# A change to a kernel

A Trainium2 kernel in raw Bass. Each change is traced through the code before it is run; then its result is given, and at the end why.

## The inputs

From the reference program:

~~~python
D_MODEL = 1024
BATCH = 1
SEQ = 128
DEPTH = 2
DEC_BATCH = 1
DEC_SEQ = 512
PAST_LEN = 128
GRID_W = 64
ROPE_BASE = 10000.0
NORM_EPS = 1e-6
NEG_INF = -1e30
QBLOCK = 128
N_BRANCH = 4
BRANCH_W = 256
RET_H = 4
RET_DK = 64
RET_DV = 64
RET_CHUNK = 128
WIN_HQ = 4
WIN_HKV = 2
WIN_HD = 64
WINDOW = 128
WIN_BLOCK = 128
DIFF_H = 4
DIFF_D = 32
DIFF_DV = 2 * DIFF_D
MLA_H = 4
MLA_NOPE = 64
MLA_ROPE = 32
MLA_V = 64
MLA_QRANK = 256
MLA_KVRANK = 128
D_FF = 2816
CONV_W = 3
IN_SPLITS = (RET_H * RET_DK, RET_H * RET_DK, RET_H * RET_DV, RET_H * RET_DV, WIN_HQ * WIN_HD, WIN_HKV * WIN_HD, WIN_HKV * WIN_HD, DIFF_H * 2 * DIFF_D, DIFF_H * 2 * DIFF_D, DIFF_H * DIFF_DV, MLA_QRANK, MLA_KVRANK, MLA_ROPE)
IN_WIDTH = sum(IN_SPLITS)
kernel_name = 'hybrid_diffusion_step'
~~~

The reference program's inputs, by name, type and shape:

~~~text
x_prompt: float32 [1, 128, 1024]
x_sample: float32 [1, 512, 1024]
state_ret: float32 [1, 2, 2, 4, 64, 64]
cache_win_k: float32 [1, 2, 128, 2, 64]
cache_win_v: float32 [1, 2, 128, 2, 64]
cache_diff_k: float32 [1, 2, 128, 4, 64]
cache_diff_v: float32 [1, 2, 128, 4, 64]
cache_mla_ckv: float32 [1, 2, 128, 128]
cache_mla_krope: float32 [1, 2, 128, 32]
c: float32 [1, 1024]
c_ctx: float32 [1024]
w_mod: float32 [2, 1024, 6144]
b_mod: float32 [2, 6144]
g_mix: float32 [2, 1024]
w_in: float32 [2, 1024, 2720]
ret_decay: float32 [2, 2, 4]
win_sink: float32 [2, 4]
diff_lambda: float32 [2, 4, 32]
g_diff: float32 [2, 64]
g_mla_q: float32 [2, 256]
w_mla_uq: float32 [2, 256, 384]
g_mla_kv: float32 [2, 128]
w_mla_ukv: float32 [2, 128, 512]
w_branch: float32 [2, 4, 256, 1024]
w_gate: float32 [2, 1024, 4096]
b_gate: float32 [2, 4096]
w_out: float32 [2, 1024, 1024]
g_ffn: float32 [2, 1024]
w_up: float32 [2, 1024, 5632]
b_up: float32 [2, 5632]
w_conv: float32 [2, 3, 5632]
b_conv: float32 [2, 5632]
w_down: float32 [2, 2816, 1024]
g_final: float32 [1024]
~~~

## The kernel

This version passes the check below. Parts that the changes do not touch are left out, as marked.

~~~python
import math
from contextlib import ExitStack
import numpy as np
import concourse.bass as bass
from concourse import mybir
F32 = mybir.dt.float32
F32R = mybir.dt.float32r
ACT = mybir.ActivationFunctionType
ALU = mybir.AluOpType
AX = mybir.AxisListType
P = 128
D = 1024
KD = D // P
DEPTH = 2
CTX = 128
LAT = 512
TOK = CTX + LAT
T = TOK // P
NL = LAT // P
HALF = TOK // 2
# ... lines 21 to 26 left out
FFT = D_FF // P
BW = 256
# ... lines 29 to 31 left out
BANK = 512
# ... lines 33 to 36 left out
G_COLS = [(0, 512), (512, 512), (1024, 512), (1536, 512), (2048, 512), (2560, 160)]
Z_BASE = (0, 5, 0, 0, 5, 2)
# ... lines 39 to 55 left out
    at, where = 0, {}
# ... lines 57 to 109 left out
HEADS = [(br, t, h) for br in (1, 2, 3) for t in range(T) for h in range(4)]
PROBS = {1: 4, 2: 6, 3: 4}
MAPS = []
for a, (br, t, h) in enumerate(HEADS):
    MAPS += [(a, c) for c in range(2 if br == 2 else 1)]
FIRST_MAP = [next(m for m, (b, _) in enumerate(MAPS) if b == a) for a in range(len(HEADS))]
N_MAPS, N_HEADS = len(MAPS), len(HEADS)
EARLY = 10
def fill_order(br):
    n, at = br - 1, 8 + 5 * (br - 1)
# ... lines 120 to 137 left out
for br in (1, 2, 3):
    FILLS += ([("gate", 16)] if br == 2 else []) + [item for step in FILL[br] for item in step]
def last_use(br, mp):
    return next(i for i, step in enumerate(FILL[br]) if ("gate", 16 * (br - 1) + 4 * mp + 3) in step)
ROUND_AT = {1: (8, 15)}
for br in (2, 3):
# ... lines 144 to 152 left out
def key_blocks(br, t):
    if br == 1:
        return [b for b, _ in window_blocks(t)]
    return [0] if t == 0 else list(range(1, T + 1))
def build(nc, a, outs):
# ... lines 158 to 160 left out
    with ctx:
        slab = nc.alloc_sbuf_tensor("slab", [P, (nc.sbuf_usable_end - 1344) // 4], F32)
        top = [1536]
        def at(name, shape, dtype=F32, offset=None):
            size = int(np.prod(shape[1:])) * 4
            if offset is None:
                offset = top[0]
                top[0] += (size + 31) // 32 * 32
            assert offset + size <= nc.sbuf_usable_end - 64, (name, offset + size)
            return nc.alloc_sbuf_tensor_at(name, shape, dtype, offset=offset)
# ... lines 171 to 173 left out
        w_hi = [at(f"w_hi{i}", [P, 2048], F32R) for i in range(WS)]
# ... lines 175 to 183 stand in the diff
        scl = at("scl", [P, 2, KD, 2])
# ... lines 185 to 193 left out
        dsum = at("dsum", [P, 4])
# ... lines 195 to 201 stand in the diff
        stat = at("stat", [P, 7, 8])
        eps_c = at("eps_c", [P, 1])
        token = at("token", [P, 1])
        BASE = (top[0] + 31) // 32 * 32
        Z0, Z1, TMP, PR, PTR, OR, FM, OTR = (BASE + b for b in (0, 10240, 20480, 26624, 36864, 41984, 47104, 69632))
# ... lines 207 to 215 left out
        post = at("post", [P, T, BW], offset=TMP)
        decay_f = at("decay_f", [P, 4, P], offset=TMP)
        decay_b = at("decay_b", [P, 4, P], offset=TMP + 2048)
# ... lines 219 to 224 stand in the diff
        dmask = at("dmask", [P, 4, P], offset=FM + 10240)
        qdec = at("qdec", [P, 4, P], offset=FM + 12288)
# ... lines 227 to 231 left out
        wq_t, wk_t = at("wq_t", [P, 2, TOK], offset=FM), at("wk_t", [P, 2, KEYS], offset=FM + 5120)
# ... lines 233 to 239 stand in the diff
        dlam = at("dlam", [P, 4, 32], offset=OTR + 19968)
        mod_row = at("mod_row", [P, 2, 256], offset=OTR + 17920)
# ... lines 242 to 266 left out
        ident = c("ident")
        ps = ctx.enter_context(nc.psum_tensor("ps", [P, 8 * BANK], F32))
        def state_of(r, n):
            return state0[:, r] if n == (0, NL - 1)[r] else states[:, r, n]
        def bank(b, lo=0, hi=BANK):
            return ps[:, b * BANK + lo:b * BANK + hi]
        def mod_col(i):
            return (7 if i >= 8 else 1 + 2 * (i % 2)) * BANK
        def mod_t_col(i):
            return 5 * BANK if i < 8 else 7 * BANK + 256
        def tok2(b):
# ... lines 278 to 284 stand in the diff
        raw_loaded = [Signal(f"raw_loaded{i}", loaded_count(max(range(i, N_UNITS, RAW)))) for i in range(RAW)]
# ... lines 286 to 293 left out
        vec_t, vec_done = Signal("vectors_transposed"), Signal("vectors_ready")
# ... lines 295 to 300 left out
        z_mm, z_done = Signal("in_product", 6 * T), Signal("z_ready", 6 * T)
# ... lines 302 to 304 left out
        b_mm, b_read, acc_sum = Signal("branch_chunk_product", 48), Signal("branch_chunk_gated", 48), Signal("gated_sum", 32)
        cache_out = Signal("cache_written", 16 * 10)
# ... lines 307 to 309 left out
        kd_done, u_mm = Signal("keys_decayed", T), Signal("state_products", T)
# ... lines 311 to 327 stand in the diff
        out_mm, x_out = Signal("out_product", 8), Signal("x_after_mixers", 8)
# ... lines 329 to 335 left out
        vstep, vstart = Signal("vector_step"), Signal("vector_start")
        def counts(li):
            def now(sig, k):
                assert k > 0
# ... lines 340 to 350 stand in the diff
# ... lines 351 to 362 left out
        def values(br, b, h):
            if br == 1:
                c0 = 64 * (h // 2)
                return z[0][:, b, 384 + c0:448 + c0] if b < T else cache[:, 128 + c0:192 + c0]
            if br == 2:
                return z[1][:, b, 64 * h:64 * h + 64] if b < T else cache[:, 512 + 64 * h:576 + 64 * h]
# ... lines 369 to 374 stand in the diff
                if runs and runs[-1][1] + runs[-1][2] == b * P and (i * P) % BANK:
# ... lines 376 to 379 left out
        LAG = 2
        STEPS = 4 * T + LAG + 2
        def prob(m):
            br = HEADS[MAPS[m][0]][0]
            q = (m - FIRST_MAP[4 * T * (br - 1)]) % PROBS[br]
            return probs[:, q, :] if q < 4 else probs_x[:, q - 4, :]
# ... lines 386 to 390 left out
        def bank7_left(item):
            kind, q = item
# ... lines 393 to 399 stand in the diff
            if kind == "in":
                (c0, n), half = G_COLS[i[0]], i[1]
# ... lines 402 to 406 left out
            if kind == "gate":
                c0 = i[0] * D + i[1] * 256
# ... lines 409 to 426 left out
        def raw_released(u):
            kind, i, split = UNITS[u]
            if split:
# ... lines 430 to 436 stand in the diff
# ... lines 437 to 443 left out
        def _(sp):
            sp.dma_start(const[:], a["const"]).then_inc(start_loaded.sem, 16)
            sp.dma_start(crow[0:8, :], a["c_ctx"].rearrange("(k p) -> k p", p=P)).then_inc(start_loaded.sem, 16)
# ... lines 447 to 455 stand in the diff
                    sp.dma_start(dst, src).then_inc(small.sem, 16)
                sp.wait_ge(raw_free.sem, now(raw_free, 1))
# ... lines 458 to 460 left out
                load(rows[56:64, 0, :], vec("g_ffn"))
                load(rows[64:96, 0, :], vec("b_gate"))
# ... lines 463 to 475 stand in the diff
# ... lines 476 to 496 left out
            for t in range(T):
                sp.wait_ge(y_done.sem, t + 1)
                dst = y_prompt.rearrange("b p d -> p b d") if t == 0 else y_sample[:, (t - 1) * P:t * P, :].rearrange("b p d -> p b d")
                sp.dma_start(dst, y_tm[:, t:t + 1, :]).then_inc(y_out.sem, 16)
            sp.wait_ge(y_out.sem, 16 * T)
# ... lines 502 to 508 stand in the diff
# ... lines 509 to 515 left out
        def _(pe):
# ... lines 517 to 526 left out
# ... lines 527 to 533 stand in the diff
# ... lines 534 to 575 left out
                def in_product(g):
                    n, base = G_COLS[g][1], Z_BASE[g]
                    for half in range(2):
# ... lines 579 to 581 left out
                        for k4, t in steps:
# ... lines 583 to 593 left out
                            if k == KD - 1:
# ... lines 595 to 604 stand in the diff
# ... lines 605 to 610 left out
                def branch_chunk(q):
# ... lines 612 to 618 stand in the diff
# ... lines 619 to 623 left out
                def attention(br):
                    head0 = 4 * T * (br - 1)
                    for i in range(STEPS):
# ... lines 627 to 649 left out
# ... lines 650 to 659 stand in the diff
                                pe.wait_ge(pt_done.sem, now(pt_done, a_))
                            for j in range(len(key_blocks(br, HEADS[a_][1]))):
                                last = tr(bank(pt_bank(br, a_), j * P, j * P + P), prob(m)[:, j * P:(j + 1) * P], ident)
# ... lines 663 to 683 stand in the diff
# ... lines 684 to 747 left out
# ... lines 748 to 754 stand in the diff
                        pe.wait_ge(ot_done.sem, now(ot_done, r))
                    b = (4, 0, 2)[r]
                    for t in range(T + (r == 2)):
                        if r == 2:
                            src = z[0][:, t, 256:384] if t < T else cache[:, 0:128]
                        else:
                            src = z[0][:, t, r * P:(r + 1) * P]
# ... lines 762 to 766 left out
# ... lines 767 to 782 stand in the diff
                    b = (4, 0, 2, 4)[r]
                    for t in range(T + (r >= 2)):
                        src = z[0][:, t, r * P:(r + 1) * P] if t < T else cache[:, 256 + (r - 2) * P:256 + (r - 1) * P]
# ... lines 786 to 791 left out
                pe.wait_ge(pt_done.sem, now(pt_done, 8 * T))
                n_item = [0]
# ... lines 794 to 806 stand in the diff
                        last = tr(bank(b, t * P, t * P + P), z[1][:, t, 256 + r * P:256 + (r + 1) * P], ident)
                    last.then_inc(mla_mm.sem, 1)
# ... lines 809 to 811 left out
                last.then_inc(mla_mm.sem, 1)
                b = slot()
# ... lines 814 to 819 stand in the diff
                    pe.wait_ge(mla_done.sem, now(mla_done, 2))
# ... lines 821 to 831 left out
                for t in range(T + 1):
                    b = slot()
# ... lines 834 to 845 stand in the diff
                    for t in range(T):
# ... lines 847 to 852 stand in the diff
                    w_hl = split_unit("gate", (3, m // 2))
                    s4 = 4 * (m % 2)
# ... lines 855 to 860 left out
                def branch_tile(m):
# ... lines 862 to 878 stand in the diff
# ... lines 879 to 969 left out
        def _(sc):
            act_ = nc.scalar.activation
            sc.wait_ge(cond_raw.sem, 1)
            act_(stat[:, 0:2, :].rearrange("p a b -> p (a b)"), cond[:], ACT.Sigmoid).then_inc(cond_sig.sem, 1)
# ... lines 974 to 982 stand in the diff
# ... lines 983 to 1016 left out
                def take_z(g):
                    n, b0 = G_COLS[g][1], Z_BASE[g]
                    for t in range(T):
                        sc.wait_ge(z_mm.sem, now(z_mm, T * g + t + 1))
                        dst = z5[:, t, :] if g == 5 else z[{1: 1, 4: 1}.get(g, 0)][:, t, :]
# ... lines 1022 to 1031 stand in the diff
                    sc.dma_start(w_br[:], a["w_branch"][one, n].rearrange("l (k p) n -> p (l k) n", p=P)).then_inc(branch_loaded.sem, 16)
                def take_gate(q):
                    n, m, half = chunk_at(q)
# ... lines 1035 to 1040 left out
                def attention(br):
                    head0 = 4 * T * (br - 1)
                    for i in range(STEPS):
                        if i < 4 * T:
# ... lines 1045 to 1047 left out
                            for m2 in range(2 if br == 2 else 1):
# ... lines 1049 to 1052 left out
                                bias = stat[:, 1, m % 8:m % 8 + 1]
                                if br == 1:
                                    act_(stat[:, 3, m % 8:m % 8 + 1], sink[:, h:h + 1], ACT.Exp, bias=bias)
                                act_(prob(m)[:, 0:nk], bank(2 * (m % 2), 0, nk), ACT.Exp, bias=bias, scale=SCALES[br],
                                     accum_out=stat[:, 2, m % 8:m % 8 + 1]).then_inc(exp_done.sem, 1)
                        if LAG <= i < 4 * T + LAG:
# ... lines 1059 to 1068 stand in the diff
                            if kind == "gate":
# ... lines 1070 to 1126 left out
                sc.wait_ge(z_done.sem, now(z_done, 3 * T))
# ... lines 1128 to 1134 stand in the diff
                        for half_ in range(2):
# ... lines 1136 to 1157 left out
                act_(st5[:, 1, 0:T], st5[:, 0, 0:T], ACT.Sqrt, bias=eps_c[:], scale=1.0 / BW).then_inc(prep_act.sem, 1)
# ... lines 1159 to 1165 stand in the diff
                    if r == 3:
# ... lines 1167 to 1173 left out
                sc.wait_ge(prep_done.sem, now(prep_done, 1))
# ... lines 1175 to 1206 stand in the diff
                def gate_tanh(m):
# ... lines 1208 to 1215 left out
                def load_x(m):
                    sc.wait_ge(mix_done.sem, now(mix_done, m + 1))
# ... lines 1218 to 1224 stand in the diff
                mix_high(1)
# ... lines 1226 to 1268 left out
        def _(ve):
# ... lines 1270 to 1280 left out
            tt(cond[:], cond[:], stat[:, 0:2, :].rearrange("p a b -> p (a b)"), ALU.mult).then_inc(cond_done.sem, 1)
# ... lines 1282 to 1289 stand in the diff
                    ve.wait_ge(vstart.sem, 2 * k - 1)
                tt((sq if k else ss)[:], x[:, k, :], x[:, k, :], ALU.mult).then_inc(vstart.sem, 1)
# ... lines 1292 to 1300 stand in the diff
                    tt(mod[:, 2 * i:2 * i + 2, :], ps[:, c0:c0 + 4].rearrange("p (m w) -> p m w", m=2),
                       vcol[:, BMOD + 2 * i:BMOD + 2 * i + 2].unsqueeze(2).to_broadcast([P, 2, 2]), ALU.add).then_inc(mod_done.sem, 1)
                def scale(i):
# ... lines 1304 to 1352 left out
                def attention(br):
                    head0 = 4 * T * (br - 1)
                    def softmax_bias(a_, m2):
# ... lines 1356 to 1370 left out
                        if br == 1:
                            ts(stat[:, 0, col], stat[:, 0, col], SCALES[br], sink[:, h:h + 1], ALU.mult, ALU.max).then_inc(vstep.sem, 1)
                            ve.wait_ge(vstep.sem, step())
# ... lines 1374 to 1417 stand in the diff
# ... lines 1418 to 1422 left out
# ... lines 1423 to 1429 stand in the diff
# ... lines 1430 to 1467 left out
                tt(lam[:], lam[:], lam_init[:], ALU.subtract).then_inc(vstep.sem, 1)
# ... lines 1469 to 1475 stand in the diff
                stt(decay_f[:], decay_f[:], K8, c("upf").unsqueeze(1).to_broadcast([P, 4, P]), ALU.mult, ALU.mult)
                stt(decay_b[:], decay_b[:], K8, c("upb").unsqueeze(1).to_broadcast([P, 4, P]), ALU.mult, ALU.mult).then_inc(vstep.sem, 1)
# ... lines 1478 to 1554 left out
                tt(zk, zk, st5[:, 0, T:2 * T].unsqueeze(2).to_broadcast([P, T, P]), ALU.mult).then_inc(vstep.sem, 1)
# ... lines 1556 to 1573 stand in the diff
                scale(1)
# ... lines 1575 to 1645 left out
                for kind, i in MLP:
                    if kind == "up":
                        conv_tile(i)
                    else:
                        for m2 in range(2):
# ... lines 1651 to 1657 stand in the diff
# ... lines 1658 to 1678 left out
~~~

## The check

Each version is built for the chip and then run in the instruction-level simulator with its race detector on. The run must end, and the outputs must be finite and agree with the reference within bounds. A version can fail by a data race, a semaphore race, a deadlock, NaN or inf, wrong values, a read of memory that it has not written, or a refusal by the build. The simulator fills memory that was never written with NaN and refuses most reads of bytes that still belong to an earlier tile.

## Change 1, to the kernel above

~~~diff
--- before.py
+++ after.py
@@ -175,9 +175,7 @@
         w_lo = [at(f"w_lo{i}", [P, 2048], F32R) for i in range(WS)]
         const = at("const", [P, n_const])
         ones = at("ones", [P, P])
-        vcol = at("vcol", [P, 316])
-        dden = at("dden", [P, 2, 4])
-        orec = at("orec", [P, 4])
+        vcol = at("vcol", [P, 317])
         cond = at("cond", [P, 16])
         cond_c = at("cond_c", [P, KD, 32])
         mod = at("mod", [P, 48, 2])
@@ -195,7 +193,6 @@
         lam = at("lam", [P, 1])
         lam_init = at("lam_init", [P, 1])
         one_minus = at("one_minus", [P, 1])
-        g_diff = at("g_diff", [P, 64])
         g_mq = at("g_mq", [P, BW])
         g_mkv = at("g_mkv", [P, P])
         st5 = at("st5", [P, 4, 20])
@@ -219,6 +216,9 @@
         probs = at("probs", [P, 4, TOK], offset=PR)
         probs_x = at("probs_x", [P, 2, TOK], offset=FM + 15488)
         probs_t = at("probs_t", [P, 2, T, P], offset=PTR)
+        probs_u = {br: at(f"probs_u{br}", [P, 2, T, P], offset=o) for br, o in ((1, FM + 11264), (2, Z0), (3, Z1))}
+        o_sq = at("o_sq", [P, 2, TOK], offset=Z0 + 5120)
+        o_rms = at("o_rms", [P, 2, TOK], offset=PTR)
         o_tm = at("o_tm", [P, T, BW], offset=OR)
         sq_kv = at("sq_kv", [P, T, P], offset=PTR)
         rqk = at("rqk", [P, 4, TOK], offset=FM)
@@ -233,7 +233,7 @@
         dq_t, dk_t = at("dq_t", [P, 2, TOK], offset=FM), at("dk_t", [P, 2, KEYS], offset=FM + 5120)
         mq_t, mk_t = at("mq_t", [P, 4, TOK], offset=FM), at("mk_t", [P, 4, KEYS], offset=FM + 10240)
         cq_t, ckv_t = at("cq_t", [P, 2, TOK], offset=PR), at("ckv_t", [P, KEYS], offset=PR + 5120)
-        o_t = at("o_t", [P, 2, TOK], offset=OTR)
+        o_t = [at("o_t0", [P, 2, TOK], offset=OTR), at("o_t1", [P, 2, TOK], offset=OR)]
         w_br = at("w_br", [P, 2, D], offset=OTR + 5120)
         gprod = at("gprod", [P, TOK], offset=OTR + 13312)
         rows = at("rows", [P, 4, P], offset=OTR + 17920)
@@ -278,7 +278,7 @@
             return ps[:, b * BANK:(b + 2) * BANK].rearrange("p (a n) -> p a n", a=2)[:, :, 0:HALF]
         def two(ap):
             return ap.rearrange("p (a n) -> p a n", a=2)
-        BMOD, GMIX, GFFN, BGATE, BUP, BCONV, WCONV = 0, 48, 56, 64, 96, 140, (184, 228, 272)
+        BMOD, GMIX, GFFN, BGATE, BUP, BCONV, GDIFF, WCONV = 0, 48, 56, 64, 96, 140, 184, (185, 229, 273)
         class Signal:
             def __init__(self, name, per_layer=1):
                 self.sem, self.per = ctx.enter_context(nc.semaphore(name)), per_layer
@@ -311,17 +311,17 @@
         st_out, s_done = Signal("context_state"), Signal("states_ready")
         rs_mm, rst_done = Signal("ret_scores", T), Signal("ret_decayed", 2 * T)
         ro_mm, ro_done = Signal("ret_out_product", T), Signal("ret_out_ready", T)
-        post_in, post_act = Signal("post_for_scalar", 4), Signal("post_by_scalar", 5)
-        ret_o, diff_o = Signal("ret_normed"), Signal("diff_normed")
-        ot_mm, ot_done = Signal("o_transposed", 6), Signal("o_t_ready", 6)
+        post_in, post_act = Signal("post_for_scalar", 2), Signal("post_by_scalar", 3)
+        ret_o, diff_o = Signal("ret_normed"), Signal("diff_normed", 2)
+        ot_mm, ot_done = Signal("o_transposed", 2), Signal("o_t_ready", 2)
         rope_done = Signal("roped", 3)
         qk_mm, qk_done = Signal("qk_transposed", 7), Signal("qk_ready", 7)
         s_mm, bias_done, exp_done = Signal("scores", N_MAPS), Signal("softmax_bias", N_MAPS), Signal("exponents", N_MAPS)
-        comb_done = Signal("maps_combined", 4 * T)
+        norm_done = Signal("probs_normed", N_HEADS)
         pt_mm, pt_done = Signal("probs_transposed", N_HEADS), Signal("probs_t_ready", N_HEADS)
-        pv_mm, oev_done = Signal("pv_product", N_HEADS), Signal("head_out", 3 * T)
+        pv_mm, oev_done = Signal("pv_product", N_HEADS // 2), Signal("heads_out", 3 * T)
         prep_in, prep_act, prep_done = Signal("mla_sums", 2), Signal("mla_by_scalar", 4), Signal("mla_normed")
-        MLA_ITEMS = 4 + T + 4 + (T + 1) + 2 + 4
+        MLA_ITEMS = 4 + 2 + T + 4 + (T + 1) + 4
         mla_mm, mla_done = Signal("mla_product", MLA_ITEMS), Signal("mla_ready", MLA_ITEMS)
         gate_mm, br_mm, gate_sig, gate_read = (Signal(n, 8) for n in ("gate_product", "branch_product", "gate_tanh", "gate_read"))
         mix_acc, mix_h, mix_done = Signal("mixed_sum", 8), Signal("mixed_high", 8), Signal("mixed_ready", 8)
@@ -340,11 +340,11 @@
                 return li * sig.per + k
             return now
         class Steps:
-            def __init__(self, base):
-                self.base, self.n = base, 0
+            def __init__(self):
+                self.n = 0
             def __call__(self):
                 self.n += 1
-                return self.base + self.n
+                return self.n
         def query(br, t, h, m):
             cols = slice(t * P, t * P + P)
             if br == 1:
@@ -369,6 +369,11 @@
             return v_mla[:, b, 64 * h:64 * h + 64]
         def pt_bank(br, a_):
             return 4 + a_ % 2 if br == 1 else 4
+        def turned(a_):
+            br, k = HEADS[a_][0], a_ % 4
+            return probs_t[:, k] if k < 2 else probs_u[br][:, k - 2]
+        def mla_bank(k):
+            return (4, 0, 2, 6)[k % 4]
         def score_runs(blocks):
             runs = []
             for i, b in enumerate(blocks):
@@ -393,7 +398,7 @@
             return {"gate": (g_out, q + 1), "branch": (b_read, q + 1), "mod": (row_done, q + 1), "mod_row": (mod_done, q + 1)}[kind]
         block = ctx.enter_context(nc.Block())
         def unit_source(kind, i, li):
-            one = bass.ds(li, 1)
+            one = slice(li, li + 1)
             cut = lambda ap: ap.rearrange("l (k p) n -> p (l k) n", p=P)
             if kind == "mod":
                 return cut(a["w_mod"][one, :, i * 256:(i + 1) * 256]), 8, 256
@@ -430,7 +435,7 @@
                 return low_ready(SPLITS.index(u))
             if kind == "mod":
                 return mod_mm, i + 1
-            return {"uq": (mla_mm, 4 + T), "ukv": (mla_mm, 4 + T + 4 + T + 1)}[kind]
+            return {"uq": (mla_mm, 6 + T), "ukv": (mla_mm, 6 + T + 4 + T + 1)}[kind]
         def parts_released(s):
             kind, i, _ = UNITS[SPLITS[s]]
             if kind == "in":
@@ -447,9 +452,9 @@
             sp.dma_start(crow[8:16, :], a["c"].rearrange("b (k p) -> (b k) p", p=P)).then_inc(start_loaded.sem, 16)
             sp.dma_start(x_tm[:, 0:1, :], a["x_prompt"].rearrange("b p d -> p b d")).then_inc(start_loaded.sem, 16)
             sp.dma_start(x_tm[:, 1:T, :], a["x_sample"].rearrange("b (t p) d -> p (b t) d", p=P)).then_inc(start_loaded.sem, 16)
-            with sp.Fori(0, DEPTH) as li:
+            for li in range(DEPTH):
                 now = counts(li)
-                one = bass.ds(li, 1)
+                one = slice(li, li + 1)
                 loads = [0]
                 def load(dst, src):
                     loads[0] += 1
@@ -463,13 +468,13 @@
                 load(rows[0:44, 1, :], vec("b_up"))
                 load(rows[44:88, 1, :], vec("b_conv"))
                 taps = lambda w: a["w_conv"][one, w:w + 1].rearrange("l w (k p) -> (l w k) p", p=P)
+                load(rows[88:89, 1, :].rearrange("p (a d) -> p a d", a=2), a["g_diff"][one].unsqueeze(1).to_broadcast([1, 2, 64]))
                 load(rows[0:44, 2, :], taps(0))
                 load(rows[44:88, 2, :], taps(1))
                 load(rows[0:44, 3, :], taps(2))
                 load(decay[:, 0:8], a["ret_decay"][one].rearrange("l r h -> l (r h)").to_broadcast([P, 8]))
                 load(sink[:], a["win_sink"][one].to_broadcast([P, 4]))
                 load(dlam[:].rearrange("p a b -> p (a b)"), a["diff_lambda"][one].rearrange("l a b -> l (a b)").to_broadcast([P, 128]))
-                load(g_diff[:], a["g_diff"][one].to_broadcast([P, 64]))
                 load(g_mq[:], a["g_mla_q"][one].to_broadcast([P, BW]))
                 load(g_mkv[:], a["g_mla_kv"][one].to_broadcast([P, P]))
                 for name, lo, n in (("cache_win_k", 0, 128), ("cache_win_v", 128, 128), ("cache_diff_k", 256, 256),
@@ -502,7 +507,7 @@
         @block.gpsimd
         def _(pool):
             pool.memset(token[:], 0.0).then_inc(raw_free.sem, 1)
-            with pool.Fori(0, DEPTH) as li:
+            for li in range(DEPTH):
                 now = counts(li)
                 for s, u in enumerate(SPLITS):
                     n = unit_cols(u)
@@ -527,7 +532,7 @@
             pe.wait_ge(xin_done.sem, KD)
             pe.wait_ge(cond_done.sem, 2)
             pe.wait_ge(made.sem, 4)
-            with pe.Fori(0, DEPTH) as li:
+            for li in range(DEPTH):
                 now = counts(li)
                 def raw_unit(kind, i=0):
                     u = UNITS.index((kind, i, False))
@@ -595,10 +600,10 @@
                                 last.then_inc(z_mm.sem, 1)
                         if half == 0:
                             last.then_inc(half_mm.sem, 1)
-                def o_transposes(br):
+                def o_transposes():
                     for c2 in range(2):
                         for t in range(T):
-                            last = tr(bank((4 if br == 3 else 2) * c2 + 2 * (br == 3), t * P, t * P + P), o_tm[:, t, c2 * P:(c2 + 1) * P], ident)
+                            last = tr(bank(2 * c2, t * P, t * P + P), o_tm[:, t, c2 * P:(c2 + 1) * P], ident)
                         last.then_inc(ot_mm.sem, 1)
                 def gate_chunk(q):
                     n, m, half = chunk_at(q)
@@ -612,7 +617,7 @@
                     n, m, half = chunk_at(q)
                     pe.wait_ge(branch_loaded.sem, now(branch_loaded, 16 * (n + 1)))
                     for k in range(2):
-                        last = mm(bank(7, 0, HALF), w_br[:, k, m * P:(m + 1) * P], o_t[:, k, half * HALF:(half + 1) * HALF],
+                        last = mm(bank(7, 0, HALF), w_br[:, k, m * P:(m + 1) * P], o_t[n % 2][:, k, half * HALF:(half + 1) * HALF],
                                   start=k == 0, stop=k == 1)
                     last.then_inc(b_mm.sem, 1)
                 def fill(item):
@@ -650,10 +655,7 @@
                         if LAG <= i < 4 * T + LAG:
                             a_ = head0 + i - LAG
                             m = FIRST_MAP[a_]
-                            if br == 2:
-                                pe.wait_ge(comb_done.sem, now(comb_done, i - LAG + 1))
-                            else:
-                                pe.wait_ge(exp_done.sem, now(exp_done, m + 1))
+                            pe.wait_ge(norm_done.sem, now(norm_done, a_ + 1))
                             if br == 1 and a_ >= 2:
                                 pe.wait_ge(pt_done.sem, now(pt_done, a_ - 1))
                             if br > 1:
@@ -663,21 +665,22 @@
                             last.then_inc(pt_mm.sem, 1)
                         for item in filling(br, i)[:1]:
                             fill(item)
-                        if LAG + 1 <= i <= 4 * T + LAG:
-                            a_ = head0 + i - LAG - 1
+                        if LAG + 1 <= i <= 4 * T + LAG and (i - LAG) % 2 == 0:
+                            a_ = head0 + i - LAG - 2
                             _, t, h = HEADS[a_]
-                            pe.wait_ge(pt_done.sem, now(pt_done, a_ + 1))
+                            pe.wait_ge(pt_done.sem, now(pt_done, a_ + 2))
                             if h == 0 and a_:
                                 pe.wait_ge(oev_done.sem, now(oev_done, T * (br - 1) + t))
                             kb = key_blocks(br, t)
                             for j, b in enumerate(kb):
-                                last = mm(bank(6, 64 * h, 64 * h + 64), probs_t[:, a_ % 2, j, :], values(br, b, h),
-                                          start=j == 0, stop=j == len(kb) - 1)
+                                for odd in range(2):
+                                    last = mm(ps[64 * odd:64 * odd + 64, 6 * BANK + 64 * h:6 * BANK + 64 * h + P], values(br, b, h + odd),
+                                              turned(a_ + odd)[:, j, :], start=j == 0, stop=j == len(kb) - 1)
                             last.then_inc(pv_mm.sem, 1)
                         for item in filling(br, i)[1:]:
                             fill(item)
                 pe.wait_ge(small.sem, now(small, 16 * N_SMALL))
-                for s, (n, c0) in enumerate(((96, 0), (88, 96), (88, 184), (44, 272))):
+                for s, (n, c0) in enumerate(((96, 0), (89, 96), (88, 185), (44, 273))):
                     last = tr(bank(0, c0, c0 + n), rows[0:n, s, :], ident[0:n, 0:n])
                 last.then_inc(vec_t.sem, 1)
                 token_sums(0)
@@ -748,7 +751,7 @@
                 fill(("gate", 8))
                 pe.wait_ge(z_done.sem, now(z_done, 3 * T))
                 pe.wait_ge(ret_o.sem, now(ret_o, 1))
-                o_transposes(0)
+                o_transposes()
                 pe.wait_ge(rope_done.sem, now(rope_done, 1))
                 for r in range(3):
                     if r:
@@ -767,16 +770,13 @@
                 pe.wait_ge(pt_done.sem, now(pt_done, 4 * T))
                 in_product(3)
                 pe.wait_ge(oev_done.sem, now(oev_done, T))
+                pe.wait_ge(b_read.sem, now(b_read, 16))
                 pe.wait_ge(mod_done.sem, now(mod_done, 13))
                 in_product(4)
                 in_product(5)
-                pe.wait_ge(z_done.sem, now(z_done, 5 * T + 2))
-                o_transposes(1)
                 pe.wait_ge(rope_done.sem, now(rope_done, 2))
                 pe.wait_ge(z_done.sem, now(z_done, 5 * T + 4))
                 for r in range(4):
-                    if r in (1, 2):
-                        pe.wait_ge(ot_done.sem, now(ot_done, 2 + r))
                     if r == 3:
                         fill(("gate", 16))
                         pe.wait_ge(qk_done.sem, now(qk_done, 4))
@@ -794,13 +794,13 @@
                 def slot():
                     k = n_item[0]
                     n_item[0] += 1
-                    if k == 1:
+                    if k == 3:
                         pe.wait_ge(oev_done.sem, now(oev_done, 2 * T))
                         pe.wait_ge(b_read.sem, now(b_read, 32))
                         pe.wait_ge(mod_done.sem, now(mod_done, 18))
                     if k >= 4:
                         pe.wait_ge(mla_done.sem, now(mla_done, k - 3))
-                    return 2 * ((k + 2) % 4)
+                    return mla_bank(k)
                 for r in range(2):
                     b = slot()
                     for t in range(T):
@@ -814,6 +814,14 @@
                 for t in range(T + 1):
                     last = tr(ps[0:32, b * BANK + t * P:b * BANK + t * P + P], z5[:, t, 128:160] if t < T else cache[:, 896:928], ident)
                 last.then_inc(mla_mm.sem, 1)
+                for c2 in range(2):
+                    b = slot()
+                    for q in range(2):
+                        for odd in range(2):
+                            rows_ = slice(64 * odd, 64 * odd + 64)
+                            last = mm(ps[rows_, (b + q) * BANK:(b + q) * BANK + HALF], ones[rows_, 0:64], o_sq[rows_, c2, q * HALF:(q + 1) * HALF],
+                                      start=True, stop=True)
+                    last.then_inc(mla_mm.sem, 1)
                 w = raw_unit("uq")
                 for t in range(T):
                     b = slot()
@@ -834,12 +842,6 @@
                     last = mm(bank(b, 0, 256), ckv_t[:, t * P:(t + 1) * P], w[:, 0, :].rearrange("p (h s d) -> p s h d", h=4, s=2)[:, 1],
                               start=True, stop=True)
                     last.then_inc(mla_mm.sem, 1)
-                pe.wait_ge(diff_o.sem, now(diff_o, 1))
-                for c2 in range(2):
-                    b = slot()
-                    for t in range(T):
-                        last = tr(bank(b, t * P, t * P + P), o_tm[:, t, c2 * P:(c2 + 1) * P], ident)
-                    last.then_inc(mla_mm.sem, 1)
                 pe.wait_ge(rope_done.sem, now(rope_done, 3))
                 for h in range(4):
                     b = slot()
@@ -847,6 +849,7 @@
                         last = tr(ps[0:96, b * BANK + t * P:b * BANK + t * P + P], z_mq[:, t, 96 * h:96 * h + 96], ident)
                     last.then_inc(mla_mm.sem, 1)
                 pe.wait_ge(mla_done.sem, now(mla_done, MLA_ITEMS))
+                pe.wait_ge(diff_o.sem, now(diff_o, 2))
                 attention(3)
                 halves = [lambda ap, q=q: ap[:, q * HALF:(q + 1) * HALF] for q in range(2)]
                 def gate_tile(m):
@@ -862,17 +865,16 @@
                     s4 = 4 * (m % 2)
                     for k in range(2):
                         for q in range(2):
-                            last = mm(bank(s4 + 2 + q, 0, HALF), w_br[:, k, m * P:(m + 1) * P], o_t[:, k, q * HALF:(q + 1) * HALF],
+                            last = mm(bank(s4 + 2 + q, 0, HALF), w_br[:, k, m * P:(m + 1) * P], o_t[1][:, k, q * HALF:(q + 1) * HALF],
                                       start=k == 0, stop=k == 1)
                     last.then_inc(br_mm.sem, 1)
                 pe.wait_ge(exp_done.sem, now(exp_done, N_MAPS))
                 pe.wait_ge(pt_done.sem, now(pt_done, N_HEADS))
                 gate_tile(0)
                 pe.wait_ge(oev_done.sem, now(oev_done, 3 * T))
+                pe.wait_ge(b_read.sem, now(b_read, 48))
                 pe.wait_ge(mod_done.sem, now(mod_done, 24))
-                o_transposes(3)
                 gate_tile(1)
-                pe.wait_ge(ot_done.sem, now(ot_done, 6))
                 pe.wait_ge(branch_loaded.sem, now(branch_loaded, 16 * NB))
                 branch_tile(0)
                 branch_tile(1)
@@ -974,9 +976,9 @@
             for k in range(KD):
                 sc.wait_ge(xin_t.sem, k + 1)
                 act_(x[:, k, :], bank(2 * (k % 3), 0, TOK), ACT.Copy).then_inc(xin_done.sem, 1)
-            with sc.Fori(0, DEPTH) as li:
+            for li in range(DEPTH):
                 now = counts(li)
-                one = bass.ds(li, 1)
+                one = slice(li, li + 1)
                 nxt = [0]
                 def round_unit():
                     s = nxt[0]
@@ -1022,10 +1024,16 @@
                         act_(dst, bank((b0 + t) % 8, 0, n), ACT.Copy).then_inc(z_done.sem, 1)
                 def store(dst, src):
                     sc.dma_start(dst, src).then_inc(cache_out.sem, 16)
-                def take_o(br):
+                def take_o():
                     for c2 in range(2):
-                        sc.wait_ge(ot_mm.sem, now(ot_mm, 2 * min(br, 2) + c2 + 1))
-                        act_(o_t[:, c2, :], bank((4 if br == 3 else 2) * c2 + 2 * (br == 3), 0, TOK), ACT.Copy).then_inc(ot_done.sem, 1)
+                        sc.wait_ge(ot_mm.sem, now(ot_mm, c2 + 1))
+                        act_(o_t[0][:, c2, :], bank(2 * c2, 0, TOK), ACT.Copy).then_inc(ot_done.sem, 1)
+                def take_heads(br, t):
+                    sc.wait_ge(pv_mm.sem, now(pv_mm, 2 * (T * (br - 1) + t + 1)))
+                    src = bank(6, 0, BW).rearrange("p (k n) -> p k n", k=2)
+                    if br == 2:
+                        act_(o_sq[:, :, t * P:(t + 1) * P], src, ACT.Square)
+                    act_(o_t[br % 2][:, :, t * P:(t + 1) * P], src, ACT.Copy).then_inc(oev_done.sem, 1)
                 def load_branch(n):
                     if n:
                         sc.wait_ge(b_mm.sem, now(b_mm, 16 * n))
@@ -1059,10 +1067,16 @@
                             a_ = head0 + i - LAG
                             nk = P * len(key_blocks(br, HEADS[a_][1]))
                             sc.wait_ge(pt_mm.sem, now(pt_mm, a_ + 1))
-                            if a_ >= 2:
-                                sc.wait_ge(pv_mm.sem, now(pv_mm, a_ - 1))
-                            act_(probs_t[:, a_ % 2].rearrange("p b q -> p (b q)")[:, 0:nk], bank(pt_bank(br, a_), 0, nk), ACT.Copy)\
+                            if a_ >= 4:
+                                sc.wait_ge(pv_mm.sem, now(pv_mm, a_ // 2 - 1))
+                            if br == 2 and a_ == head0 + 2:
+                                sc.wait_ge(cache_out.sem, now(cache_out, 16 * 10))
+                            if br == 3 and a_ == head0:
+                                sc.wait_ge(diff_o.sem, now(diff_o, 2))
+                            act_(turned(a_).rearrange("p b q -> p (b q)")[:, 0:nk], bank(pt_bank(br, a_), 0, nk), ACT.Copy)\
                                 .then_inc(pt_done.sem, 1)
+                        if i >= LAG + 5 and (i - LAG - 2) % 4 == 3:
+                            take_heads(br, (i - LAG - 2) // 4)
                         for kind, q in filling(br, i):
                             if kind == "mod":
                                 take_row(q)
@@ -1128,7 +1142,7 @@
                 store(o_win_k[0, one].rearrange("l p h d -> p (l h d)"), z[0][:, 0, 256:384])
                 store(o_win_v[0, one].rearrange("l p h d -> p (l h d)"), z[0][:, 0, 384:512])
                 take_gate(8)
-                take_o(0)
+                take_o()
                 for r in range(3):
                     sc.wait_ge(qk_mm.sem, now(qk_mm, r + 1))
                     if r == 2:
@@ -1159,7 +1173,6 @@
                 take_z(5)
                 sc.wait_ge(z_done.sem, now(z_done, 6 * T))
                 act_(sq_kv[:], z5[:, :, 0:128], ACT.Square).then_inc(prep_act.sem, 1)
-                take_o(1)
                 sc.wait_ge(prep_in.sem, now(prep_in, 2))
                 act_(st5[:, 1, T:2 * T], st5[:, 0, T:2 * T], ACT.Sqrt, bias=eps_c[:], scale=1.0 / P).then_inc(prep_act.sem, 1)
                 for r in range(4):
@@ -1175,32 +1188,28 @@
                 store(o_ckv[0, one].rearrange("l p d -> p (l d)"), z5[:, 0, 0:128])
                 store(o_krope[0, one].rearrange("l p d -> p (l d)"), z5[:, 0, 128:160])
                 attention(2)
-                sc.wait_ge(cache_out.sem, now(cache_out, 16 * 10))
                 load_branch(2)
                 k = 0
                 def take(dst, rows_, n, src=None):
                     nonlocal k
                     sc.wait_ge(mla_mm.sem, now(mla_mm, k + 1))
-                    b = 2 * ((k + 2) % 4)
+                    b = mla_bank(k)
                     act_(dst, ps[0:rows_, b * BANK:b * BANK + n] if src is None else src(b), ACT.Copy).then_inc(mla_done.sem, 1)
                     k += 1
                 for r in range(2):
                     take(cq_t[:, r, :], P, TOK)
                 take(ckv_t[:], P, KEYS)
                 take(mk_t[64:96, :, :], 32, KEYS, lambda b: ps[0:32, b * BANK:b * BANK + KEYS].unsqueeze(1).to_broadcast([32, 4, KEYS]))
-                sc.wait_ge(post_in.sem, now(post_in, 3))
-                act_(post[:], o_tm[:], ACT.Square).then_inc(post_act.sem, 1)
+                for c2 in range(2):
+                    sc.wait_ge(mla_mm.sem, now(mla_mm, k + 1))
+                    act_(two(o_rms[:, c2, :]), tok2(mla_bank(k)), ACT.Sqrt, bias=eps_c[:], scale=1.0 / 64).then_inc(mla_done.sem, 1)
+                    k += 1
                 for t in range(T):
-                    if t == 2:
-                        sc.wait_ge(post_in.sem, now(post_in, 4))
-                        act_(st5[:, 3, :], st5[:, 2, :], ACT.Sqrt, bias=eps_c[:], scale=1.0 / 64).then_inc(post_act.sem, 1)
                     take(z_mq[:, t, :], P, 384)
                 for h in range(4):
                     take(mk_t[0:64, h, :], 64, KEYS)
                 for t in range(T + 1):
                     take(v_mla[:, t, :], P, BW)
-                for c2 in range(2):
-                    take(o_t[:, c2, :], P, TOK)
                 for h in range(4):
                     take(mq_t[0:96, h, :], 96, TOK)
                 attention(3)
@@ -1218,7 +1227,6 @@
                     sc.dma_start(x[:, m, :], x_saved[:, m, :]).then_inc(x_loaded.sem, 16)
                 load_branch(3)
                 gate_tanh(0)
-                take_o(3)
                 gate_tanh(1)
                 round_unit()
                 mix_high(0)
@@ -1282,8 +1290,7 @@
             ve.wait_ge(cond_done.sem, 1)
             cond_k = cond[:].rearrange("p (w k) -> p k w", w=2)
             V.tensor_copy(cond_c[:, :, 0:2], cond_k).then_inc(cond_done.sem, 1)
-            base = ve.alloc_register("vector_base")
-            ve.reg_mov(base, 0)
+            step = Steps()
             for k in range(KD):
                 ve.wait_ge(xin_done.sem, k + 1)
                 if k >= 2:
@@ -1292,9 +1299,8 @@
                 ve.wait_ge(vstart.sem, max(1, 2 * k))
                 if k:
                     tt(ss[:], ss[:], sq[:], ALU.add).then_inc((vstart if k < KD - 1 else ss_done[0]).sem, 1)
-            with ve.Fori(0, DEPTH) as li:
+            for li in range(DEPTH):
                 now = counts(li)
-                step = Steps(ve.snap(base))
                 def take_mod(i):
                     ve.wait_ge(mod_t.sem, now(mod_t, i + 1))
                     c0 = mod_t_col(i)
@@ -1374,44 +1380,30 @@
                             ts(stat[:, 1, col], stat[:, 0, col], -1.0, None, ALU.mult).then_inc(bias_done.sem, 1)
                         else:
                             ts(stat[:, 1, col], stat[:, 0, col], -SCALES[br], None, ALU.mult).then_inc(bias_done.sem, 1)
+                    def probs_normed(a_):
+                        nk = P * len(key_blocks(br, HEADS[a_][1]))
+                        m = FIRST_MAP[a_]
+                        maps = 2 if br == 2 else 1
+                        c0 = m % 8
+                        den, rec = stat[:, 2, c0:c0 + maps], stat[:, 4, c0:c0 + maps]
+                        ve.wait_ge(exp_done.sem, now(exp_done, m + maps))
+                        if br == 1:
+                            tt(stat[:, 5, c0:c0 + 1], den, stat[:, 3, c0:c0 + 1], ALU.add).then_inc(vstep.sem, 1)
+                            ve.wait_ge(vstep.sem, step())
+                            den = stat[:, 5, c0:c0 + 1]
+                        V.reciprocal(rec, den).then_inc(vstep.sem, 1)
+                        ve.wait_ge(vstep.sem, step())
+                        p = prob(m)[:, 0:nk]
+                        if br == 2:
+                            p2 = prob(m + 1)[:, 0:nk]
+                            ts(p2, p2, stat[:, 4, c0 + 1:c0 + 2], lam[:], ALU.mult, ALU.mult).then_inc(vstep.sem, 1)
+                            ve.wait_ge(vstep.sem, step())
+                            stt(p, p, stat[:, 4, c0:c0 + 1], p2, ALU.mult, ALU.add).then_inc(norm_done.sem, 1)
+                        else:
+                            ts(p, p, rec, None, ALU.mult).then_inc(norm_done.sem, 1)
                     for i in range(STEPS):
-                        if i >= LAG + 5 and (i - LAG - 2) % 4 == 3:
-                            t = (i - LAG - 2) // 4
-                            a_ = head0 + 4 * t
-                            ve.wait_ge(pv_mm.sem, now(pv_mm, a_ + 4))
-                            if t == 0 and br < 3:
-                                ve.wait_ge(ot_mm.sem, now(ot_mm, 2 * br))
-                            if t == 0 and br == 3:
-                                ve.wait_ge(mla_mm.sem, now(mla_mm, MLA_ITEMS - 4))
-                            src = bank(6, 0, BW)
-                            if br == 2:
-                                den = dden[:, (a_ // 4) % 2, :]
-                                ve.wait_ge(comb_done.sem, now(comb_done, 4 * t + 4))
-                            else:
-                                c0 = FIRST_MAP[a_] % 8
-                                ve.wait_ge(exp_done.sem, now(exp_done, FIRST_MAP[a_] + 4))
-                                den = stat[:, 2, c0:c0 + 4]
-                                if br == 1:
-                                    tt(stat[:, 4, c0:c0 + 4], den, stat[:, 3, c0:c0 + 4], ALU.add).then_inc(vstep.sem, 1)
-                                    ve.wait_ge(vstep.sem, step())
-                                    den = stat[:, 4, c0:c0 + 4]
-                            V.reciprocal(orec[:], den).then_inc(vstep.sem, 1)
-                            ve.wait_ge(vstep.sem, step())
-                            tt(o_tm[:, t, :].rearrange("p (h d) -> p h d", h=4), src.rearrange("p (h d) -> p h d", h=4),
-                               orec[:].unsqueeze(2).to_broadcast([P, 4, 64]), ALU.mult).then_inc(oev_done.sem, 1)
-                        if br == 2 and 1 <= i <= 4 * T:
-                            a_ = head0 + i - 1
-                            nk = P * len(key_blocks(br, HEADS[a_][1]))
-                            m = FIRST_MAP[a_]
-                            ve.wait_ge(exp_done.sem, now(exp_done, m + 2))
-                            c0 = m % 8
-                            V.reciprocal(stat[:, 4, c0:c0 + 1], stat[:, 2, c0 + 1:c0 + 2]).then_inc(vstep.sem, 1)
-                            V.tensor_copy(dden[:, (a_ // 4) % 2, a_ % 4:a_ % 4 + 1], stat[:, 2, c0:c0 + 1])
-                            ve.wait_ge(vstep.sem, step())
-                            stt(stat[:, 5, c0:c0 + 1], stat[:, 4, c0:c0 + 1], lam[:], stat[:, 2, c0:c0 + 1], ALU.mult, ALU.mult).then_inc(vstep.sem, 1)
-                            ve.wait_ge(vstep.sem, step())
-                            stt(prob(m)[:, 0:nk], prob(m + 1)[:, 0:nk], stat[:, 5, c0:c0 + 1], prob(m)[:, 0:nk], ALU.mult, ALU.add)\
-                                .then_inc(comb_done.sem, 1)
+                        if 1 <= i <= 4 * T:
+                            probs_normed(head0 + i - 1)
                         if i < 4 * T:
                             for m2 in range(2 if br == 2 else 1):
                                 softmax_bias(head0 + i, m2)
@@ -1423,7 +1415,7 @@
                 heads = lambda ap: ap.rearrange("p t (h d) -> p (t h) d", h=4)
                 wide20 = lambda ap: ap.unsqueeze(2).to_broadcast([P, 20, 64])
                 ve.wait_ge(vec_t.sem, now(vec_t, 1))
-                V.tensor_copy(vcol[:], bank(0, 0, 316)).then_inc(vec_done.sem, 1)
+                V.tensor_copy(vcol[:], bank(0, 0, 317)).then_inc(vec_done.sem, 1)
                 ve.wait_ge(vec_done.sem, now(vec_done, 1))
                 ts(vcol[:, BGATE:BGATE + 32], vcol[:, BGATE:BGATE + 32], 0.5, None, ALU.mult).then_inc(vstep.sem, 1)
                 ve.wait_ge(vstep.sem, step())
@@ -1469,7 +1461,7 @@
                 ve.wait_ge(vstep.sem, step())
                 ts(one_minus[:], lam_init[:], -1.0, 1.0, ALU.mult, ALU.add).then_inc(vstep.sem, 1)
                 ve.wait_ge(vstep.sem, step())
-                ts(g_diff[:], g_diff[:], one_minus[:], None, ALU.mult).then_inc(vstep.sem, 1)
+                ts(vcol[:, GDIFF:GDIFF + 1], vcol[:, GDIFF:GDIFF + 1], one_minus[:], None, ALU.mult).then_inc(vstep.sem, 1)
                 ve.wait_ge(vstep.sem, step())
                 ve.wait_ge(tab_exp.sem, now(tab_exp, 2))
                 K8 = 64 ** -0.5
@@ -1556,18 +1548,13 @@
                 ve.wait_ge(vstep.sem, step())
                 tt(zk, zk, g_mkv[:].unsqueeze(1).to_broadcast([P, T, P]), ALU.mult).then_inc(prep_done.sem, 1)
                 attention(2)
-                ve.wait_ge(oev_done.sem, now(oev_done, 2 * T))
-                V.tensor_copy(stat[:, 6, 0:1], stat[:, 4, 0:1]).then_inc(post_in.sem, 1)
-                ve.wait_ge(post_act.sem, now(post_act, 4))
-                V.tensor_reduce(st5[:, 2, :], heads(post[:]), AX.X, ALU.add).then_inc(post_in.sem, 1)
-                ve.wait_ge(post_act.sem, now(post_act, 5))
-                V.reciprocal(st5[:, 0, :], st5[:, 3, :]).then_inc(vstep.sem, 1)
-                ve.wait_ge(vstep.sem, step())
-                tt(heads(o_tm[:]), heads(o_tm[:]), wide20(st5[:, 0, :]), ALU.mult).then_inc(vstep.sem, 1)
-                ve.wait_ge(vstep.sem, step())
-                tt(heads(o_tm[:]), heads(o_tm[:]), g_diff[:].unsqueeze(1).to_broadcast([P, 20, 64]), ALU.mult).then_inc(diff_o.sem, 1)
+                for c2 in range(2):
+                    ve.wait_ge(mla_done.sem, now(mla_done, 4 + c2 + 1))
+                    V.reciprocal(o_rms[:, c2, :], o_rms[:, c2, :]).then_inc(vstep.sem, 1)
+                    ve.wait_ge(vstep.sem, step())
+                    stt(o_t[0][:, c2, :], o_t[0][:, c2, :], vcol[:, GDIFF:GDIFF + 1], o_rms[:, c2, :], ALU.mult, ALU.mult).then_inc(diff_o.sem, 1)
                 rope(z_mq[:, 1:T, :].rearrange("p t (h c) -> p t h c", h=4)[:, :, :, 64:96], 4, 8, c("c8"), c("s8"), rope_tmp[3][:],
-                     lambda t: ve.wait_ge(mla_done.sem, now(mla_done, 4 + t + 1)))\
+                     lambda t: ve.wait_ge(mla_done.sem, now(mla_done, 6 + t + 1)))\
                     .then_inc(rope_done.sem, 1)
                 attention(3)
                 ve.wait_ge(mod_done.sem, now(mod_done, 24))
@@ -1651,7 +1638,6 @@
                             take_down(i[0], 2 * i[1] + m2)
                 ts(lam_init[:], lam_init[:], LAM_DECAY, 0.8 * (1 - LAM_DECAY), ALU.mult, ALU.add).then_inc(vstep.sem, 1)
                 ve.wait_ge(vstep.sem, step())
-                ve.reg_add(base, base, step.n)
             ve.wait_ge(gfin.sem, 16)
             ve.wait_ge(yst_done.sem, 1)
             V.reciprocal(st5[:, 1, 0:T], st5[:, 3, 0:T]).then_inc(yrec.sem, 1)
~~~

### Trace

1. Hunks in order.
 - SBUF: `dden`, `orec`, `g_diff` go; `vcol` becomes 317 wide; new `probs_u` (FM+11264, Z0, Z1), `o_sq` (Z0+5120), `o_rms` (PTR), `o_t` a pair at OTR and OR.
 - Vector columns: `GDIFF`=184, `WCONV` shifts by one.
 - Signals: `post_in`, `post_act`, `diff_o`, `ot_mm`, `ot_done`, `pv_mm`, `MLA_ITEMS` get new counts; `norm_done` replaces `comb_done`.
 - `Steps` loses its register base; all `Fori` become Python loops, `one` a slice.
 - PE: PV gives transposed heads in pairs on bank 6; later `o_transposes` go; two mean-square products join the MLA items; `slot` reorders banks.
 - ScalarE: `take_heads` evacuates PV; new waits on `cache_out` and `diff_o` stand before the copy into `turned`; Sqrt fills `o_rms`.
 - VectorE: `probs_normed` normalises before transposition; the diff norm works on `o_t[0]`.

2. Vector columns. Row groups 96, 89, 88, 44 start at 0, 96, 185, 273 and end at 317. BUP is 96..139, BCONV 140..183, GDIFF 184, taps at 185, 229, 273: equal to `WCONV`. One load of `g_diff` leaves and one enters, so `N_SMALL` holds. Row 88 holds the 64 gains twice, so partition p gets gain p%64. The transposes wait on `small`, and `vec_done` precedes the scaling by `one_minus`. Bank 0 holds 317 of 512 columns.

3. Unrolling. Is `vstep` still counted right in layer 1? `step = Steps()` stands before the loop and `n` runs on; the removed `reg_add(base, base, step.n)` did the same. Each new `vstep` increment is followed by one `ve.wait_ge(vstep.sem, step())`: br 1 has two, br 2 two, br 3 one, and the diff norm two. `now` returns `li * sig.per + k` on integers.

4. PV shapes. `values` is [128 keys, 64] as stationary, `turned(...)[:, j, :]` is [128 keys, 128 queries]; the output is 64 partitions × 128 columns. For h=0 columns are 0..127, for h=2 128..255; odd heads go to partitions 64..127. Both heads share t, so `kb` is right for both. Does interleaving two groups in bank 6 lose sums? The Trainium skill's PSUM page says the clear covers bank × written quadrants; odd 0 uses quadrants 0-1, odd 1 quadrants 2-3. The h=2 start clears bits only after the h=0 group is complete, and the data remain. `take_heads` splits 256 columns as (k n), k=2, matching head h = 2k+odd.

5. PV schedule, LAG=2, T=5. Pairs issue at i=4 (heads 0,1), i=6 (2,3), ... i=22 (18,19): ten per branch, 30 per layer, the constant. At i=4 the wait is `pt_done` 2, supplied by ScalarE at i=2,3. Head 4 at ScalarE i=6 reuses slot 0 and needs `pv_mm` 1, from PE i=4. Head 6 needs 2, from i=6. `take_heads` runs at i=7, 11, 15, 19, 23 with `pv_mm` 2, 4, ... 10; PE at i=8 needs `oev_done` 1, from i=7. The last trip, i=23, is inside STEPS=24. No cycle.

6. Normalisation. VectorE at i handles head i-1 after `exp_done`; PE transposes head i-2 after `norm_done` a_+1. For br 2, p2 becomes p2·rec1·lam and p becomes p·rec0+p2: the old sum already divided by the first denominator. Columns: br 2 starts at map 20, so c0=4 and even throughout; c0+1 stays in 8. Can exp m+8 overwrite `stat[:, 2]` early? It uses the bias of a later head, and VectorE issues that after the reciprocal whose `vstep` it waited for. Prob slots: br 1 head i reuses head i-4, whose `pt_mm` ScalarE awaited at i-2; br 2 reuses head i-3, awaited at i-1.

7. `probs_u` bytes. Each is 5120. br 1: FM+11264..16384; `wk_t` ends at 5120+6144=11264. It covers part of `dmask` and `qdec`, retention data; ScalarE's `take_o` waits on `ot_mm`, which follows PE's `ret_o`, before it can write. `probs_x` begins at 15488, but is written in br 2, after ScalarE awaited the last br 1 `pv_mm`. The occupants of lines 227-231 are left out.

8. br 2 at Z0: z[0] holds diff q and k. ScalarE writes slot 2 only after `cache_out` 160, so the stores have read; the qk transposes were consumed before. `o_sq` is first written at i=7, past that wait at i=4. The printed stores stand before `attention(2)`; that all ten do is not shown.

9. br 3 at Z1: z[1] supplied diff values and mla q; MLA takes precede. Placement of `v_mla` is left out. If `z_mq` lies on `o_sq`, its writes come after ScalarE's `mla_mm` 6, when PE has read `o_sq`.

10. `o_t`. `o_t[1]` lies on `o_tm`; `take_o` awaited both transposes of `o_tm` before attention(1). `o_t[0]` of branch 0 is rewritten in br 2 only after br 2 PV, and PE issued that after `b_read` 16. `o_t[1]` in br 3 follows `b_read` 32 in `slot`. Branch 2 chunks follow `diff_o` 2. Whether a mixing buffer at OR is live during `branch_tile` is not printed.

11. MLA items: 2+1+1+2+5+4+6+4=25, and 4+2+5+4+6+4=25. Releases at 6+T=11 and 21 match. Banks 4, 0, 2, 6: k=0..2 are clear by `pt_done` 8T, k=3 takes bank 6-7 after `oev_done` 2T, `b_read` 32 and `mod_done` 18. k=4 reuses bank 4 after `mla_done` 1. ScalarE uses the same `mla_bank(k)`.

12. Mean square. `ones[64:128, 0:64]` by `o_sq[64:128]` to partitions 64..127. Do two row tiles collide in one bank? AWS's tiling guide, as the skill's PSUM page quotes it, forbids different row tiles accessing one bank at the same time; the measured TensorE collision is for one bank × quadrant, and these use different quadrants. A small doubt stays. `o_sq` is complete by `oev_done` 2T, whose Copy follows the Square in ScalarE's FIFO.

13. `o_rms` overwrites `probs_t` after the last br 2 `pv_mm`. VectorE waits `mla_done` 5 and 6, and ScalarE waits `diff_o` 2 before br 3's first `probs_t` write. PE waits `mla_done` 25 and `diff_o` 2; neither depends on attention(3). The scalars and sign match the old norm.

14. Removed waits. `ot_done` in the qk loop guarded banks 0-3 against O copies that no longer exist; `z_done` 5T+4 covers banks 4, 5. `z_done` 5T+2 is weaker than that one. `post_in` 3, 4 and `post_act` 4, 5 go with their users; retention keeps 2 and 3. At the end `oev_done` 3T and `b_read` 48 guard banks 6 and 7 before `gate_tile(1)`.

15. No printed line yields a fault. The riskiest new access is the reuse of PTR by `o_rms`, closed by `sc.wait_ge(diff_o.sem, now(diff_o, 2))`. What remains is unseen occupants of OR, Z1 and FM, and row tiles sharing a bank. Forecast: it should pass; if not, a data race.

Verdict before the run: it passes the check (chance of passing: 75 in 100).

### Result

The version passed the check. It also gave the right result on a Trainium2 chip.

## Why change 1 passed

A near version failed with a data race:

~~~text
PsumBankConflict: PSUM bank conflict (core 0): PE WRITE(ps) and the earlier DVE READ(ps) both use PSUM bank 7, partitions 0-31, and nothing orders them: the earlier instruction is DVE instruction #683 and engine PE is only synchronized with DVE instructions through #682.
[cut]
~~~

From that version to this one:

~~~diff
--- before.py
+++ after.py
@@ -771,4 +771,5 @@
                 in_product(3)
                 pe.wait_ge(oev_done.sem, now(oev_done, T))
+                pe.wait_ge(b_read.sem, now(b_read, 16))
                 pe.wait_ge(mod_done.sem, now(mod_done, 13))
                 in_product(4)
@@ -872,4 +873,5 @@
                 gate_tile(0)
                 pe.wait_ge(oev_done.sem, now(oev_done, 3 * T))
+                pe.wait_ge(b_read.sem, now(b_read, 48))
                 pe.wait_ge(mod_done.sem, now(mod_done, 24))
                 gate_tile(1)
~~~

The easiest place to break is PSUM bank 7. `branch_chunk` writes `bank(7, 0, HALF)`; its reader, by the message, is DVE. Next, `in_product(4)` uses bank 7: `Z_BASE[4]` is 5 and `take_z` reads `bank((b0 + t) % 8, 0, n)`, so t=2 lands there. At the end `branch_tile(1)` has `s4` = 4 and writes banks 6 and 7.

Before the change, `oev_done` was raised by a VectorE `tt` queued with the bank-7 reads, so PE's wait on it could also order earlier DVE reads. `take_heads` now raises it from ScalarE, so at the end of branch 3 the wait no longer covers VectorE's last bank-7 read; what PE otherwise awaited, such as `norm_done`, orders only earlier VectorE work. The line that holds is `pe.wait_ge(b_read.sem, now(b_read, 48))`, matching 16 chunks per branch; branch 2's wait for 32 already stood in `slot`.

The near version lacks the `b_read` waits for 16 and 48. Its message shows PE writing bank 7 against DVE read #683, with PE synchronized only through #682. Which of the two sites it hit is not named; each alone is not run. The skill's PSUM page gives the rule: two engines on one bank and quadrant must be ordered, and on the chip such a collision raises an error.

The trace in hindsight. The forecast was right. Step 1 slips in listing `MLA_ITEMS` among the new counts: the old sum, 4+5+4+6+2+4, is 25 as well.

Steps 10, 11 and 14 cite the `b_read` waits for 16, 32 and 48. Step 14 ties 48 to "guard banks 6 and 7", but 16 is used in step 10 for `o_t[0]` alone; that `in_product(4)` enters bank 7 is not traced, nor what order was lost when `oev_done` moved from VectorE to ScalarE. Step 15 names the `o_rms` reuse as the riskiest access instead. Recounted: 25 MLA items, releases 11 and 21, ten pairs per branch all hold.

Steps 7 to 10 leaned on left-out occupants and stores; the pass shows no fault there on this run. Step 12's row-tile doubt is settled for this kernel by the right result on the chip.

To carry over. When the increment of a semaphore moves from one engine to another, list every wait on it and ask which other accesses of the old engine that wait was ordering, PSUM bank reads first; each that nothing else awaited still orders needs an order of its own now.
